# A change to a kernel

A Trainium2 kernel in raw Bass for eight cores. Each change is traced through the code before it is run; then its result is given, and at the end why.

## The reference

~~~python
import math
import jax, jax.numpy as jnp
from jax import lax
import numpy as np
D_MODEL = 1024
BATCH = 8
SEQ = 2048
DEPTH = 2
F32 = jnp.float32
EPS = 1e-6
N_SUB = 3
D_FF = ((8 * D_MODEL // 3 + 127) // 128) * 128
FFN_RES_WEIGHT = 0.5
D_MIX = D_MODEL
POOL_WINDOWS = (2, 4, 8, 16)
N_POOL = len(POOL_WINDOWS)
POOL_WIDTH = D_MIX // 2
POOL_GD = POOL_WIDTH // N_POOL
SGU_WIDTH = D_MIX // 2
SGU_HEADS = 4
SGU_HD = SGU_WIDTH // SGU_HEADS
CHUNK = 128
SSM_WIDTH = D_MIX
SSM_GROUP = 16
SSM_GROUPS = SSM_WIDTH // SSM_GROUP
SSM_STATE = 64
DT_MIN = 1e-3
DT_MAX = 1e-1
N_EVEN = (DEPTH + 1) // 2
N_ODD = DEPTH // 2
kernel_name = 'hybrid_pool_sgu_s5_macaron_adaln'
def rmsnorm(x, g):
    xf = x.astype(F32)
    y = xf * lax.rsqrt(jnp.mean(xf * xf, axis=-1, keepdims=True) + EPS)
    return (y * g.astype(F32)).astype(x.dtype)
def sublayer(x, fn, mod_k, g_pre, g_post, res_weight):
    shift, scale, gate = mod_k[:, 0, None, :], mod_k[:, 1, None, :], mod_k[:, 2, None, :]
    h = rmsnorm(x, g_pre) * (1.0 + scale) + shift
    y = rmsnorm(fn(h), g_post)
    return x + res_weight * gate * y
def swiglu(h, w_in, w_out):
    a, b = jnp.split(h @ w_in, 2, axis=-1)
    return (jax.nn.silu(a) * b) @ w_out
def pool_mixer(a, w_group, ch_scale):
    s_len = a.shape[1]
    cs = jnp.cumsum(a.astype(F32), axis=1)
    pos = jnp.arange(1, s_len + 1, dtype=F32)[None, :, None]
    diffs = []
    for g, w in enumerate(POOL_WINDOWS):
        sl = slice(g * POOL_GD, (g + 1) * POOL_GD)
        c_g = cs[..., sl]
        lagged = jnp.pad(c_g, ((0, 0), (w, 0), (0, 0)))[:, :s_len]
        mean = (c_g - lagged) / jnp.minimum(pos, float(w))
        diffs.append(mean - a[..., sl].astype(F32))
    d = jnp.stack(diffs, axis=2).astype(a.dtype)
    y = jnp.einsum('bsgi,gio->bsgo', d, w_group)
    return y.reshape(a.shape) * ch_scale
def sgu_mixer(z, ln_g, ln_b, w_s, b_s):
    u, v = jnp.split(z, 2, axis=-1)
    bsz, s_len, _ = u.shape
    vf = v.astype(F32).reshape(bsz, s_len, SGU_HEADS, SGU_HD)
    mu = jnp.mean(vf, axis=-1, keepdims=True)
    var = jnp.mean(jnp.square(vf - mu), axis=-1, keepdims=True)
    vn = ((vf - mu) * lax.rsqrt(var + EPS)).reshape(bsz, s_len, SGU_WIDTH) * ln_g + ln_b
    vn = vn.astype(u.dtype).reshape(bsz, s_len // CHUNK, CHUNK, SGU_HEADS, SGU_HD)
    causal = jnp.tril(jnp.ones((CHUNK, CHUNK), dtype=bool))
    w = jnp.where(causal[None], w_s, 0.0)
    s = jnp.einsum('hts,bcshd->bcthd', w, vn) + b_s.T[None, None, :, :, None]
    return u * s.reshape(bsz, s_len, SGU_WIDTH)
def s5_mixer(u, lam_re, lam_im, b_re, b_im, c_re, c_im, d_skip, log_dt, w_glu):
    bsz, s_len, _ = u.shape
    lam = lax.complex(lam_re.astype(F32), lam_im.astype(F32))
    dt = jnp.exp(log_dt.astype(F32))[:, None]
    lam_bar = jnp.exp(lam * dt)
    bmat = lax.complex(b_re.astype(F32), b_im.astype(F32))
    b_bar = ((lam_bar - 1.0) / lam)[..., None] * bmat
    cmat = lax.complex(c_re.astype(F32), c_im.astype(F32))
    uf = u.astype(F32)
    ug = uf.reshape(bsz, s_len, SSM_GROUPS, SSM_GROUP).astype(jnp.complex64)
    bu = jnp.einsum('gpn,bsgn->bsgp', b_bar, ug)
    a_seq = jnp.broadcast_to(lam_bar, (1, s_len) + lam_bar.shape)
    def combine(left, right):
        a_l, x_l = left
        a_r, x_r = right
        return a_r * a_l, a_r * x_l + x_r
    _, states = lax.associative_scan(combine, (a_seq, bu), axis=1)
    y = jnp.einsum('gnp,bsgp->bsgn', cmat, states).real.reshape(bsz, s_len, SSM_WIDTH)
    y = y + d_skip.astype(F32) * uf
    g = jax.nn.gelu(y).astype(u.dtype)
    a, b = jnp.split(g @ w_glu, 2, axis=-1)
    return a * jax.nn.sigmoid(b)
def setup_inputs(seed: int = 0) -> dict:
    key = jax.random.key(seed)
    ks = iter(jax.random.split(key, 32))
    def nrm(shape, scale):
        return jax.random.normal(next(ks), shape, F32) * scale
    D = D_MODEL
    x = nrm((BATCH, SEQ, D), 1.0)
    c = nrm((BATCH, D), 1.0)
    ada_w = nrm((DEPTH, D, N_SUB * 3 * D), 0.5 * D ** -0.5)
    ada_b = nrm((DEPTH, N_SUB * 3 * D), 0.02)
    norm_pre = 1.0 + nrm((DEPTH, N_SUB, D), 0.02)
    norm_post = 1.0 + nrm((DEPTH, N_SUB, D), 0.02)
    ffn_w_in = nrm((DEPTH, 2, D, 2 * D_FF), D ** -0.5)
    ffn_w_out = nrm((DEPTH, 2, D_FF, D), D_FF ** -0.5)
    ab_w_in = nrm((N_EVEN, D, POOL_WIDTH + 2 * SGU_WIDTH), D ** -0.5)
    pool_w = nrm((N_EVEN, N_POOL, POOL_GD, POOL_GD), POOL_GD ** -0.5)
    pool_scale = 1.0 + nrm((N_EVEN, POOL_WIDTH), 0.1)
    sgu_ln_g = 1.0 + nrm((N_EVEN, SGU_WIDTH), 0.02)
    sgu_ln_b = nrm((N_EVEN, SGU_WIDTH), 0.02)
    sgu_w = nrm((N_EVEN, SGU_HEADS, CHUNK, CHUNK), 0.5 * CHUNK ** -0.5)
    sgu_b = 1.0 + nrm((N_EVEN, SGU_HEADS, CHUNK), 0.02)
    ab_w_out = nrm((N_EVEN, POOL_WIDTH + SGU_WIDTH, D), (POOL_WIDTH + SGU_WIDTH) ** -0.5)
    ssm_w_in = nrm((N_ODD, D, SSM_WIDTH), D ** -0.5)
    n_idx = jnp.arange(SSM_STATE, dtype=F32)
    ssm_lam_re = -0.5 + nrm((N_ODD, SSM_GROUPS, SSM_STATE), 0.01)
    ssm_lam_im = jnp.pi * n_idx + nrm((N_ODD, SSM_GROUPS, SSM_STATE), 0.01)
    ssm_b_re = nrm((N_ODD, SSM_GROUPS, SSM_STATE, SSM_GROUP), (2 * SSM_GROUP) ** -0.5)
    ssm_b_im = nrm((N_ODD, SSM_GROUPS, SSM_STATE, SSM_GROUP), (2 * SSM_GROUP) ** -0.5)
    ssm_c_re = nrm((N_ODD, SSM_GROUPS, SSM_GROUP, SSM_STATE), SSM_STATE ** -0.5)
    ssm_c_im = nrm((N_ODD, SSM_GROUPS, SSM_GROUP, SSM_STATE), SSM_STATE ** -0.5)
    ssm_d = nrm((N_ODD, SSM_WIDTH), 1.0)
    ssm_log_dt = jax.random.uniform(next(ks), (N_ODD, SSM_GROUPS), F32,
                                    math.log(DT_MIN), math.log(DT_MAX))
    ssm_w_glu = nrm((N_ODD, SSM_WIDTH, 2 * D), SSM_WIDTH ** -0.5)
    return {'x': x, 'c': c, 'ada_w': ada_w, 'ada_b': ada_b,
            'norm_pre': norm_pre, 'norm_post': norm_post,
            'ffn_w_in': ffn_w_in, 'ffn_w_out': ffn_w_out,
            'ab_w_in': ab_w_in, 'pool_w': pool_w, 'pool_scale': pool_scale,
            'sgu_ln_g': sgu_ln_g, 'sgu_ln_b': sgu_ln_b, 'sgu_w': sgu_w, 'sgu_b': sgu_b,
            'ab_w_out': ab_w_out, 'ssm_w_in': ssm_w_in,
            'ssm_lam_re': ssm_lam_re, 'ssm_lam_im': ssm_lam_im,
            'ssm_b_re': ssm_b_re, 'ssm_b_im': ssm_b_im,
            'ssm_c_re': ssm_c_re, 'ssm_c_im': ssm_c_im,
            'ssm_d': ssm_d, 'ssm_log_dt': ssm_log_dt, 'ssm_w_glu': ssm_w_glu}
def reference(x, c, ada_w, ada_b, norm_pre, norm_post, ffn_w_in, ffn_w_out,
              ab_w_in, pool_w, pool_scale, sgu_ln_g, sgu_ln_b, sgu_w, sgu_b, ab_w_out,
              ssm_w_in, ssm_lam_re, ssm_lam_im, ssm_b_re, ssm_b_im, ssm_c_re, ssm_c_im,
              ssm_d, ssm_log_dt, ssm_w_glu):
    cond = jax.nn.silu(c)
    for l in range(DEPTH):
        mod = (cond @ ada_w[l] + ada_b[l]).reshape(-1, N_SUB, 3, D_MODEL)
        i = l // 2
        x = sublayer(x, lambda h: swiglu(h, ffn_w_in[l, 0], ffn_w_out[l, 0]),
                     mod[:, 0], norm_pre[l, 0], norm_post[l, 0], FFN_RES_WEIGHT)
        if l % 2 == 0:
            def mix(h):
                z = h @ ab_w_in[i]
                y_a = pool_mixer(z[..., :POOL_WIDTH], pool_w[i], pool_scale[i])
                y_b = sgu_mixer(jax.nn.gelu(z[..., POOL_WIDTH:]), sgu_ln_g[i], sgu_ln_b[i],
                                sgu_w[i], sgu_b[i])
                return jnp.concatenate([y_a, y_b], axis=-1) @ ab_w_out[i]
        else:
            def mix(h):
                return s5_mixer(h @ ssm_w_in[i], ssm_lam_re[i], ssm_lam_im[i],
                                ssm_b_re[i], ssm_b_im[i], ssm_c_re[i], ssm_c_im[i],
                                ssm_d[i], ssm_log_dt[i], ssm_w_glu[i])
        x = sublayer(x, mix, mod[:, 1], norm_pre[l, 1], norm_post[l, 1], 1.0)
        x = sublayer(x, lambda h: swiglu(h, ffn_w_in[l, 1], ffn_w_out[l, 1]),
                     mod[:, 2], norm_pre[l, 2], norm_post[l, 2], FFN_RES_WEIGHT)
    return x
~~~

## The kernel

This version passes the check below. Parts that the changes do not touch are left out, as marked.

~~~python
import contextlib
import numpy as np
import concourse.bass as bass
import concourse.mybir as mybir
from concourse.bass_utils import run_bass_kernel_spmd
F32 = mybir.dt.float32
BF16 = mybir.dt.bfloat16
AF = mybir.ActivationFunctionType
ALU = mybir.AluOpType
D = 1024
S = 2048
HS = 1024
DFF = 2816
NM = 22
EPS = 1e-6
ENGS = ("pe", "act", "dve", "pool", "sp")
ORDER = [(0, 0, 0.5), (0, 1, 1.0), (0, 2, 0.5), (1, 0, 0.5), (1, 1, 1.0), (1, 2, 0.5)]
GRAN = 256
SLACK = 700.0
TABLE_SET = {AF.Silu: "silu", AF.Sin: "silu", AF.Ln: "nle", AF.Exp: "nle", AF.Gelu_apprx_tanh: "gelu", AF.Sigmoid: "sig"}
def heap_push(h, item):
    h.append(item)
    i = len(h) - 1
    while i > 0 and h[i] < h[(i - 1) // 2]:
        j = (i - 1) // 2
        h[i], h[j] = h[j], h[i]
        i = j
# ... lines 28 to 43 left out
class View:
    def __init__(self, ap, key, n, space, f32, far=False):
        self.ap, self.key, self.n, self.space, self.f32, self.far = ap, key, n, space, f32, far
class Prog:
    def __init__(self, nc):
        self.nc = nc
        self.ops = []
        self.last_w = {}
        self.readers = {}
        self.chan_last = {}
        self.batch_last = {}
    def granules(self, keys):
        out = []
        for name, lo, hi in keys:
            out.extend((name, g) for g in range(lo // GRAN, (hi + GRAN - 1) // GRAN))
        return out
# ... lines 60 to 93 left out
    def finish_batches(self):
        for o in self.ops:
            extra = set()
            for d in o["deps"]:
                p = self.ops[d]
                if p["chan"] is not None and not (o["chan"] == p["chan"] and o["batch"] == p["batch"]):
                    extra.add(self.batch_last[p["batch"]])
            o["deps"] |= extra
            if o["i"] in o["deps"]:
                raise ValueError("a batch waits for itself")
            if any(d > o["i"] for d in o["deps"]):
                raise ValueError("a batch is split by its reader")
# ... lines 106 to 170 left out
    def emit(self, final_wait_eng="sp"):
# ... lines 172 to 211 left out
        with contextlib.ExitStack() as st:
            esem = {e: st.enter_context(nc.semaphore("s_" + e)) for e in ENGS}
            csem = {c: st.enter_context(nc.semaphore("c_%d" % i)) for i, c in enumerate(total)}
            block = st.enter_context(nc.Block())
            def make(e):
                def body(eng):
                    for o in ops:
                        if o["eng"] != e:
                            continue
                        for key, val in waits[o["i"]]:
                            if key[0] == "chan":
                                eng.wait_ge(csem[key[1]], val)
                            else:
                                eng.wait_ge(esem[key[1]], self.ops[val]["cnt"])
                        inst = o["fn"](eng)
                        if o["chan"] is not None:
# ... lines 228 to 239 left out
class Sb:
    def __init__(self, handle, name, nbytes):
        self.name, self.nbytes = name, nbytes
        self.h = {True: handle, False: handle.bitcast(BF16)}
    def view(self, off, dims, f32, p0, np_):
        sz = 4 if f32 else 2
        if off % sz:
# ... lines 247 to 258 left out
        return View(ap, (self.name, lo * sz * fine, hi * sz * fine), n, "sb", f32, abs(dims[-1][0]) * sz >= 32)
    def f(self, off, dims, p0=0, np_=128):
        return self.view(off, dims, True, p0, np_)
    def b(self, off, dims, p0=0, np_=128):
        return self.view(off, dims, False, p0, np_)
def build():
    nc = bass.Bass("TRN2", target_bir_lowering=False)
    def din(name, shape):
        return nc.dram_tensor(name, list(shape), F32, kind="ExternalInput").ap()
# ... lines 268 to 298 left out
    Ud = [nc.dram_tensor("Ud_scr%d" % p, [8192, 128], BF16, kind="Internal").ap() for p in range(2)]
    Yd = [nc.dram_tensor("Yd_scr%d" % p, [8192, 128], BF16, kind="Internal").ap() for p in range(2)]
    Td = nc.dram_tensor("Td_scr", [128, 8192], BF16, kind="Internal").ap()
    Kd = nc.dram_tensor("Kd_scr", [16, 64 * 240], BF16, kind="Internal").ap()
    Bd = nc.dram_tensor("Bd_scr", [128, 8192], BF16, kind="Internal").ap()
    Cd = nc.dram_tensor("Cd_scr", [128, 8192], BF16, kind="Internal").ap()
    Xs = [nc.dram_tensor("Xs_scr%d" % p, [1024, 1024], F32, kind="Internal").ap() for p in range(2)]
    Ad = nc.dram_tensor("Ad_scr", [128, 672], F32, kind="Internal").ap()
    d_out = nc.dram_tensor("outT", [D, S], F32, kind="ExternalOutput").ap()
    st = contextlib.ExitStack()
    with st:
        def sb(name, nbytes):
            return Sb(st.enter_context(nc.sbuf_tensor(name, [128, nbytes // 4], F32)), name, nbytes)
        NRING = 5
        X = sb("xT_sb", 65536)
        U = sb("Ureg", 45056)
        Y = sb("Yreg", 32768)
        H = [sb("HA", 16384), sb("HB", 16384)]
        RING = sb("ring", NRING * 4096)
        SQ = sb("sqt", 2048)
        RS = sb("rstd", 8192)
        COND = sb("cond", 2048)
        CST = sb("consts", 3840)
        ps_t = st.enter_context(nc.psum_tensor("ps", [128, 4096], F32))
        ps_h = {True: ps_t, False: ps_t.bitcast(BF16)}
        def PS(bank, col=0, dims=((1, 512),), f32=True, p0=0, np_=128):
            w = 4096 if f32 else 8192
            per = w // 8
            ap = bass.AP(ps_h[f32], p0 * w + bank * per + col, [[w, np_]] + [list(d) for d in dims])
            n = 1
            for _, c in dims:
                n *= c
            hi = col + sum(s * (c - 1) for s, c in dims)
            return View(ap, ("ps", bank * GRAN, (bank + hi // per + 1) * GRAN), n, "ps", f32)
        P = Prog(nc)
        def keys(*views):
            return [v.key for v in views if isinstance(v, View)]
        def raw(v):
            return v.ap if isinstance(v, View) else v
        def rw(outs, ins):
            r = keys(*ins)
            return r, keys(*outs) + [k for k in r if k[0] == "ps"]
        def mm(o, l, r, start=True, stop=True, cls=0, after=(), slack=SLACK):
            P.op("pe", lambda e: e.matmul(o.ap, l.ap, r.ap, start=start, stop=stop), reads=keys(l, r), writes=keys(o),
                 cost=max(0.8 * l.n, r.n / 2.4 + 2.2) * (4 if r.f32 else 1), cls=cls, after=after, slack=slack)
        def tr(o, i, ident, cls=-1):
            P.op("pe", lambda e: e.transpose(o.ap, i.ap, ident.ap), reads=keys(i, ident), writes=keys(o), cost=120.0, cls=cls, slack=2500.0)
        def act(o, i, func, bias=0.0, scale=1.0, cls=1, after=()):
            r, w = rw([o], [i, bias, scale])
            c = 186.0 + 0.833 * i.n + (93.0 if isinstance(bias, View) else 0) + (93.0 if isinstance(scale, View) else 0)
            if i.far or o.far:
                c += 0.85 * i.n
            P.op("act", lambda e: e.activation(out=o.ap, in_=i.ap, func=func, bias=raw(bias), scale=raw(scale)),
                 reads=r, writes=w, cost=c, cls=cls, fset=TABLE_SET.get(func), after=after)
        def tt(o, a, b, op, cls=1):
            r, w = rw([o], [a, b])
            P.op("dve", lambda e: e.tensor_tensor(out=o.ap, in0=a.ap, in1=b.ap, op=op), reads=r, writes=w,
                 cost=(a.n * (1.75 if o.far else 1.0) + 151) / 0.96, cls=cls)
        def stt(o, a, s, b, op0, op1, cls=1):
            r, w = rw([o], [a, s, b])
            P.op("dve", lambda e: e.scalar_tensor_tensor(out=o.ap, in0=a.ap, scalar=raw(s), in1=b.ap, op0=op0, op1=op1),
                 reads=r, writes=w, cost=(a.n + 200) / 0.96, cls=cls)
        def ts(o, a, s1, s2, op0, op1=None, cls=1):
            r, w = rw([o], [a, s1, s2])
            if op1 is None:
                fn = lambda e: e.tensor_scalar(out=o.ap, in0=a.ap, scalar1=raw(s1), scalar2=None, op0=op0)
            else:
                fn = lambda e: e.tensor_scalar(out=o.ap, in0=a.ap, scalar1=raw(s1), scalar2=raw(s2), op0=op0, op1=op1)
            P.op("dve", fn, reads=r, writes=w, cost=(a.n / 2 + 151) / 0.96, cls=cls)
        def plus(o, a, b):
            P.op("pool", lambda e: e.tensor_tensor(out=o.ap, in0=a.ap, in1=b.ap, op=ALU.add), reads=keys(a, b), writes=keys(o),
                 cost=250.0 + 2.2 * a.n)
        def cp(o, a, cls=1):
            r, w = rw([o], [a])
            P.op("dve", lambda e: e.tensor_copy(out=o.ap, in_=a.ap), reads=r, writes=w, cost=(a.n / 2 + 151) / 0.96, cls=cls)
        def ms(o, val, cls=1):
            P.op("dve", lambda e: e.memset(o.ap, val), writes=keys(o), cost=(o.n + 100) / 0.96, cls=cls)
        def dma(q, o, i, chan, batch, nbytes, reads=(), writes=(), cls=1, tgt=0.0, after=()):
            P.op(q, lambda e: e.dma_start(out=raw(o), in_=raw(i)), reads=list(reads) + keys(i), writes=list(writes) + keys(o),
                 chan=chan, batch=batch, cost=530.0 if q == "pool" else 400.0, nbytes=nbytes, cls=cls, tgt=tgt, after=after)
        c_off = [0]
        def const(nbytes):
            o = c_off[0]
            c_off[0] += (nbytes + 63) // 64 * 64
            if c_off[0] > CST.nbytes:
                raise ValueError("consts")
            return o
# ... lines 386 to 394 left out
        def own(v, nm, i, n):
            v.key = (nm, i * GRAN, (i + n) * GRAN)
            return v
        def modc(s, i, n=1):
            v = CST.f(o_mod + (s * 24 + i) * 4, [[1, n]])
            return own(v, "mod0", i, n) if s == 0 else v
        def gsc(s, k, n=1):
            v = CST.f(o_gs + (s * 8 + k) * 4, [[1, n]])
            return own(v, "gs0", k, n) if s == 0 else v
        coefc = lambda s, k, n=1: CST.f(o_coef + (s * 8 + k) * 4, [[1, n]])
        x_at = lambda k, t, n=512: X.f((t // HS) * 32768 + k * 4096 + (t % HS) * 4, [[1, n]])
        h_at = lambda p, k, t, n=512: H[p].b(k * 2048 + t * 2, [[1, n]])
        y_at = lambda k, nn, n=512, yb=None: (yb or Y).f(k * 4096 + nn * 2048, [[1, n]])
# ... lines 408 to 410 left out
        def bat():
            batch_n[0] += 1
            return batch_n[0]
        def ring_load(src, n, f32=False, after=()):
            if f32:
                s = NRING - 1
            else:
                s = ring_n[0] % (NRING - 1)
                ring_n[0] += 1
            v = (RING.f if f32 else RING.b)(s * 4096, [[1, n]])
            dma("sp" if f32 else "pool", v, src, ("ring", s, f32), bat(), 128 * n * 4, after=after)
            return s
# ... lines 423 to 427 left out
        def load_x(n, after=()):
            b = bat()
            for k in range(8):
                dma("sp", x_at(k, n * 512), d_x[k * 128:(k + 1) * 128, n * 512:(n + 1) * 512], "x%d" % n, b, 262144, after=after)
        load_x(0)
        act(SQ.b(0, [[1, 1024]], 0, 1), crow, AF.Silu)
        for half in range(2):
            mm(PS(2 + half), CST.b(o_ones, [[1, 128]], 0, 1), SQ.b(half * 1024, [[1, 512]], 0, 1))
            act(COND.b(half * 1024, [[1, 512]]), PS(2 + half), AF.Copy, scale=1024.0)
        def mod_tile(s, mt, slot_view):
            l, sub, _ = ORDER[s]
            o = modc(s, mt)
            P.op("dve", lambda e: e.scalar_tensor_tensor(out=slot_view.ap, in0=slot_view.ap, scalar=1.0, in1=COND.b(0, [[1, 1024]]).ap,
                                                         op0=ALU.mult, op1=ALU.mult, accum_out=o.ap),
                 reads=keys(slot_view, COND.b(0, [[1, 1024]])), writes=keys(slot_view, o), cost=1400.0, cls=0, after=mark[7:8])
        def mod_fin(s, which):
            l, sub, rw_ = ORDER[s]
            ab = lambda lo, n: CST.f(o_adab + (l * 72 + sub * 24 + lo) * 4, [[1, n]])
            np_ = lambda o: CST.f(o + (l * 24 + sub * 8) * 4, [[1, 8]])
            if which == 0:
                tt(modc(s, 0, 16), modc(s, 0, 16), ab(0, 16), ALU.add)
                stt(gsc(s, 0, 8), modc(s, 8, 8), 1.0, np_(o_npre), ALU.add, ALU.mult)
            else:
                tt(modc(s, 16, 8), modc(s, 16, 8), ab(16, 8), ALU.add)
                stt(coefc(s, 0, 8), modc(s, 16, 8), float(rw_), np_(o_npost), ALU.mult, ALU.mult)
# ... lines 453 to 479 left out
        def mod_feed(rate):
            mod_acc[0] += rate
            while mod_queue and (mod_acc[0] >= 1.0 or mod_queue[0][1] in ("a", "b")):
                s_, mt = mod_queue.pop(0)
                if mt == "a":
# ... lines 485 to 487 left out
                else:
                    l, sub, _ = ORDER[s_]
                    slot = ring_load(d_ada[l, sub * 24 + mt], 1024, f32=True)
                    mod_tile(s_, mt, RING.f(slot * 4096, [[1, 1024]]))
                    mod_acc[0] -= 1.0
        def mod_need(s_, part):
            while (s_, part) in mod_queue:
                mod_acc[0] = max(mod_acc[0], 0.0)
                mod_feed(1.0)
        sq_n = [0]
        PRE_CHAIN = ()
        POST_CHAIN = ((5, 0), (0, 0), (0, 1), (2, 0), (2, 1), (3, 0), (3, 1), (5, 1))
        def stat_to(chain, i, acc, n=512):
            if chain and i == 0:
                return acc
            sq_n[0] += 1
            return SQ.b((sq_n[0] % 2) * 1024, [[1, n]])
        def stat(chain, i, bank, acc, q, slack=SLACK, after=()):
            if not chain or i >= 6:
                if chain and i == 6:
                    plus(q, acc, q)
                mm(bank, ones, q, start=(i == (6 if chain else 0)), stop=(i == 7), cls=-1, slack=slack if not chain or slack > SLACK else 4000.0, after=after)
            elif i > 0:
                plus(acc, acc, q)
        ncls = [1]
        def pre_norm(s, p, yb=None):
            mod_need(s, "a")
            for nn in range(2):
                pre_stats(s, p, nn)
            for nn in range(2):
                pre_rstd(nn)
            for nn in range(2):
                pre_h(s, p, nn, yb)
        def pre_stats(s, p, nn, slot=None, after=()):
            chain = (s, p) in PRE_CHAIN
            acc = RS.f(4096, [[1, 512]])
            for k in range(8):
                q = acc if chain and k == 0 else (RS.b(6144 + (k % 2) * 1024, [[1, 512]]) if slot is None else slot(k))
                act(q, x_at(k, p * HS + nn * 512), AF.Square, after=after, cls=ncls[0])
                stat(chain, k, PS(6 + nn), acc, q, after=after)
        def pre_rstd(nn):
            r = RS.f(4096 + nn * 2048, [[1, 512]])
            act(r, PS(6 + nn), AF.Ln, bias=EPS)
            act(r, r, AF.Exp, scale=-0.5, cls=-2)
        def pre_h(s, p, nn, yb=None, share=False):
            r = RS.f(4096 + nn * 2048, [[1, 512]])
            for k in range(8):
                tt(y_at(k, nn, yb=yb), x_at(k, p * HS + nn * 512), r, ALU.mult, cls=ncls[0])
                if share and k % 2:
                    ts(h_at(p, k, nn * 512), y_at(k, nn, yb=yb), gsc(s, k), modc(s, k), ALU.mult, ALU.add, cls=0)
                    continue
                act(h_at(p, k, nn * 512), y_at(k, nn, yb=yb), AF.Identity, bias=modc(s, k), scale=gsc(s, k), cls=ncls[0])
        def post_norm(s, p, perm=False, store=False, yb=None, blocks=((0, 512, 0), (512, 512, 1))):
            mod_need(s, "b")
            r2 = {}
            for t, n, bk in blocks:
                r2[t] = RS.f(t * 4, [[1, n]])
                act(r2[t], PS(4 + bk, 0, [[1, n]]), AF.Ln, bias=EPS)
                act(r2[t], r2[t], AF.Exp, scale=-0.5, cls=-2)
            for t, n, bk in blocks:
                for k in range(8):
                    y = (yb or Y).f(k * 4096 + t * 4, [[1, n]])
                    stt(y, y, coefc(s, k), r2[t], ALU.mult, ALU.mult, cls=ncls[0])
                    if perm:
                        xv = X.f(p * 32768 + k * 4096 + t // 128 * 4, [[1, 4], [8, 128]])
                        tt(xv, xv, (yb or Y).f(k * 4096 + t * 4, [[128, 4], [1, 128]]), ALU.add)
                    else:
                        xv = x_at(k, p * HS + t, n)
                        tt(xv, xv, y, ALU.add, cls=ncls[0])
                    if store:
                        dma("sp", d_out[k * 128:(k + 1) * 128, p * HS + t:p * HS + t + n], xv, ("out", p), 0, 512 * n,
                            writes=[("out", (k * 8 + p * 4 + t // 256) * GRAN, (k * 8 + p * 4 + (t + n) // 256) * GRAN)])
        def half_norm(s, p, s2, p2, nn, yb=None):
            post_norm(s, p, yb=yb, blocks=((nn * 512, 512, nn),))
            pre_stats(s2, p2, nn)
            pre_rstd(nn)
        def evac(bank, j, nn, chain=False, yb=None, on_act=False, sums=None):
            y = y_at(j, nn, yb=yb)
            act(y, PS(bank), AF.Copy, cls=0)
            acc = (sums or RS).f((16384 if sums else 0) + nn * 2048, [[1, 512]])
            q = stat_to(chain, j, acc)
            if on_act:
                act(q, PS(bank), AF.Square, cls=0)
            else:
                tt(q, PS(bank), y, ALU.mult, cls=0)
            stat(chain, j, PS(4 + nn), acc, q)
        last = [None]
        def win(s, p, feed, lo=0, hi=NM):
            l, sub, _ = ORDER[s]
            f = 0 if sub == 0 else 1
            if s == 0 and p == 0 and lo == 0:
                slots = [ring_load(d_win[l, f, m], 2048, after=[ada_dma[(9, 12)[m]] if m < 2 else x1_dma[0]]) for m in range(4)]
                for i, (m, nn) in enumerate(((0, 0), (1, 0), (2, 0), (0, 1), (1, 1), (3, 0), (2, 1), (3, 1))):
                    pa = (i % 2) * 2
                    if i == 2:
                        pre_stats(0, 0, 1, slot=lambda k: U.b(36864 + k * 1024, [[1, 512]]), after=[last[0], mark[1] - 1])
                        pre_rstd(1)
                        pre_h(0, 0, 1)
                    for which, bank in ((0, pa), (1, pa + 1)):
                        for k in range(8):
                            mm(PS(bank), rb(slots[m], k * 256 + which * 128), h_at(p, k, nn * 512), start=(k == 0), stop=(k == 7))
                    last[0] = len(P.ops) - 1
                    act(u_at(m, nn), PS(pa), AF.Silu, cls=0)
                    tt(u_at(m, nn), PS(pa + 1), u_at(m, nn), ALU.mult, cls=0)
                    mark.append(len(P.ops) - 1)
                return
            for m in range(lo, hi):
                slot = ring_load(d_win[l, f, m], 2048)
                for nn in range(2):
                    pa, pb = nn * 2, nn * 2 + 1
                    for which, bank in ((0, pa), (1, pb)):
                        for k in range(8):
                            mm(PS(bank), rb(slot, k * 256 + which * 128), h_at(p, k, nn * 512), start=(k == 0), stop=(k == 7))
                    act(u_at(m, nn), PS(pa), AF.Silu, cls=0)
                    tt(u_at(m, nn), PS(pb), u_at(m, nn), ALU.mult, cls=0)
                mod_feed(feed)
        def wout(s, p, feed, each=None, mid=None, js=range(8), sums=None):
            l, sub, _ = ORDER[s]
            f = 0 if sub == 0 else 1
            for j in js:
                base = (j % 2) * 2
                for half in range(2):
                    slot = ring_load(d_wout[l, f, j, :, half * 1408:(half + 1) * 1408], 1408)
                    for nn in range(2):
                        for kk in range(11):
                            m = half * 11 + kk
                            mm(PS(base + nn), rb(slot, kk * 128), u_at(m, nn), start=(m == 0), stop=(m == NM - 1))
                    if mid is not None and half == 0:
                        mid(j * 2, 2 - base)
                for nn in range(2):
                    evac(base + nn, j, nn, (s, p) in POST_CHAIN, sums=sums)
                if each is not None:
                    each(j, [len(P.ops) - 2])
                if mid is not None:
                    mid(j * 2 + 1, base)
                mod_feed(feed)
        place = lambda i: (H[0], i * 2816) if i < 5 else (X, (i - 5) * 2816)
        def load_last(i, after):
            buf, off = place(i)
            dma("pool", buf.b(off, [[1, 1408]]), d_wout[1, 1, i // 2, :, i % 2 * 1408:(i % 2 + 1) * 1408], ("wl", i), bat(), 720896, after=after)
        def wout_last(s, p):
            cnt = 0
            for t, n, bk in ((0, 512, 0), (512, 256, 1), (768, 256, 2)):
                bk = 4 + bk
                for j in range(8):
                    bank = cnt % 4
                    cnt += 1
                    for m in range(NM):
                        buf, off = place(j * 2 + m // 11)
                        mm(PS(bank, 0, [[1, n]]), buf.b(off + (m % 11) * 256, [[1, 128]]), U.b(m * 2048 + t * 2, [[1, n]]), start=(m == 0), stop=(m == NM - 1))
                    y = Y.f(j * 4096 + t * 4, [[1, n]])
                    act(y, PS(bank, 0, [[1, n]]), AF.Copy, cls=0)
                    acc = RS.f(t * 4, [[1, n]])
                    q = stat_to((s, p) in POST_CHAIN, j, acc, n)
                    tt(q, PS(bank, 0, [[1, n]]), y, ALU.mult, cls=0)
                    if t == 0 and j < 6:
                        load_last(10 + j, [len(P.ops) - 1])
                    stat((s, p) in POST_CHAIN, j, PS(bk, 0, [[1, n]]), acc, q, slack=SLACK + 1.0)
                post_norm(s, p, store=True, blocks=((t, n, bk - 4),))
        PI = float(np.pi)
        def s5_setup():
            b1 = bat()
            so = {}
            off = [0]
            def alloc(nm, nbytes):
                so[nm] = off[0]
                off[0] += (nbytes + 255) // 256 * 256
            for nm in ("lamre", "lamim", "dt", "ar", "ai", "mag", "s2", "sn", "cs", "Lr", "Li", "nr", "den", "qr", "qi", "t0", "t1"):
                alloc(nm, 128)
            alloc("pw", 2304)
# ... lines 658 to 669 left out
            HB = H[1]
# ... lines 671 to 677 left out
            def t_(o, a, b, op):
                tt(o, a, b, op, **ce)
# ... lines 680 to 704 left out
            def cmul(orr, oi, ar_, ai_, br_, bi_, t, o):
                t_(t, ai_, bi_, ALU.mult)
                t_(o, ar_, br_, ALU.mult)
                t_(orr, o, t, ALU.subtract)
                t_(t, ai_, br_, ALU.mult)
                t_(o, ar_, bi_, ALU.mult)
                t_(oi, o, t, ALU.add)
# ... lines 712 to 791 left out
        HA, HB_ = H[0], H[1]
        M_V = [(X, 0), (Y, 0)]
        M_YC = [(X, 16384), (HA, 0)]
        M_W = [(HB_, 0), (U, 32768)]
        M_C = [(HB_, 8192), (U, 40704)]
        M_BN = [(HB_, 12288), (U, 32768 + 6912)]
        def at(m, p, off, dims, f32=False):
            r, o = m[p]
            return (r.f if f32 else r.b)(o + off, dims)
# ... lines 801 to 820 left out
        def mixer0_copy():
            dma("sp", at(M_C, 1, 0, [[1, 1024]], True), at(M_C, 0, 0, [[1, 1024]], True), "m0c", bat(), 524288)
        own_w = {"v": (Y, 16384, d_abv), "p": (X, 8192, d_abp), "u": (Y, 24576, d_abu)}
        pair = [0]
        def mixer0_weights(nm, i):
            r, o, src = own_w[nm]
            dma("pool", r.b(o + i * 4096, [[1, 2048]]), src[i], ("mw", nm, i), bat(), 1048576)
        m_slots = {}
        def weights(p, nm, i, off, n):
            if p == 0:
                r, o, _ = own_w[nm]
                return r.b(o + i * 4096 + off * 2, [[1, n]])
            return rb(m_slots[nm, i], off, n)
        def need(p, nm, i):
            if p == 1 and (nm, i) not in m_slots:
                m_slots[nm, i] = ring_load(own_w[nm][2][i], 2048)
        def abin_v(p, tcs):
            need(p, "v", 0)
            need(p, "v", 1)
            for tc in tcs:
                bank = tc % 4 if p else pair[0] + tc % 2
                for k in range(8):
                    mm(PS(bank), h_at(p, k, tc * 128, 128), weights(p, "v", k // 4, (k % 4) * 512, 512), start=(k == 0), stop=(k == 7))
                act(at(M_V, p, tc * 2048, [[1, 512]], True), PS(bank), AF.Gelu_apprx_tanh, cls=0)
                for hd in range(4):
                    v = at(M_V, p, tc * 2048 + hd * 512, [[1, 128]], True)
                    bn = at(M_BN, p, (tc * 4 + hd) * 24, [[1, 6]], True)
                    P.op("dve", lambda e, v=v, bn=bn: e.bn_stats(out=bn.ap, in_=v.ap), reads=keys(v), writes=keys(bn), cost=292.0)
# ... lines 849 to 865 left out
        def pool_mm(p, g, nn, dst):
            need(p, "p", g // 2)
            bank = (g % 2) * 2 + nn if p else pair[0] + nn
            for k in range(8):
                mm(PS(bank), weights(p, "p", g // 2, k * 256 + (g % 2) * 128, 128), h_at(p, k, nn * 512), start=(k == 0), stop=(k == 7))
            act(dst, PS(bank), AF.Copy, cls=0)
        def pool_out(p, g, nn, cur, a, fix=False):
            w = (2, 4, 8, 16)[g]
            d = lambda n: at(M_W, p, 6912 if p == 0 else 4608, [[1, n]])
            stt(d(512), cur(0, 512), 1.0 / w, a(0, 512), ALU.mult, ALU.subtract, cls=p)
            if fix:
                f = cur(0, w - 1)
                tt(f, f, CST.f(o_inv, [[1, w - 1]]), ALU.mult)
                tt(d(w - 1), f, a(0, w - 1), ALU.subtract)
            mm(PS(6 + nn), poolw(p, g), d(512), cls=-1)
            act(yc(p, g, nn * 512), PS(6 + nn), AF.Identity, scale=pscale(g), cls=0)
# ... lines 882 to 920 left out
        def abin_u(p, gs):
            for g in gs:
                need(p, "u", g // 2)
                for nn in range(2):
                    bank = (g % 2) * 2 + nn if p else pair[0] + nn
                    for k in range(8):
                        mm(PS(bank), weights(p, "u", g // 2, k * 256 + (g % 2) * 128, 128), h_at(p, k, nn * 512), start=(k == 0), stop=(k == 7))
                    act(yc(p, 4 + g, nn * 512), PS(bank), AF.Gelu_apprx_tanh, cls=0)
        def sgu(p, hds=range(4)):
            for hd in hds:
                for nn in range(2):
                    bank = 6 + nn
                    for q in range(4):
                        mm(PS(bank, q * 128, [[1, 128]]), vhat(p, nn * 4 + q, hd), wm(p, hd), cls=-1)
                    stt(PS(bank, 0, [[128, 4], [1, 128]]), PS(bank, 0, [[128, 4], [1, 128]]), lng(hd),
                        at(M_C, p, hd * 512, [[0, 4], [1, 128]], True), ALU.mult, ALU.add, cls=p)
                    o = yc(p, 4 + hd, nn * 512)
                    tt(o, PS(bank), o, ALU.mult, cls=p)
        a_slot = [None]
        def about(p, yb, feed):
            for j in range(8):
                if j % 2 == 0:
# ... lines 943 to 951 left out
                mod_feed(feed)
        def about_sums(yb):
            for nn in range(2):
                for j in range(8):
                    sq_n[0] += 1
                    q = SQ.b((sq_n[0] % 2) * 1024, [[1, 512]])
                    act(q, y_at(j, nn, yb=yb), AF.Square)
                    mm(PS(4 + nn), ones, q, start=(j == 0), stop=(j == 7), cls=-1)
        o_T, o_B, o_C, o_At = 0, 4096, 8192, 12288
        o_tmp, o_xb, o_u8 = 16384, 20480, 24576
        def ssm_in(p):
            R, base, slots = (Y, 0, 8) if p == 0 else (U, 32768, 5)
            uv = Ud[p].rearrange("(m j q) c -> m q j c", j=8, q=128)
            for mt in range(8):
                if mt % 2 == 0:
                    slot = ring_load(d_ssmin[mt // 2], 2048)
                us = base + (mt % slots) * 2048
                for nn in range(2):
                    bank = (mt % 2) * 2 + nn
                    for k in range(8):
                        mm(PS(bank), rb(slot, k * 256 + (mt % 2) * 128), h_at(p, k, nn * 512), start=(k == 0), stop=(k == 7))
                    act(R.b(us + nn * 128, [[128, 8], [1, 64]]), PS(bank, 0, [[1, 8], [8, 64]]), AF.Copy, cls=0)
                dma("sp", uv[mt], R.b(us, [[128, 8], [1, 128]]), ("ud", mt), bat(), 262144,
                    writes=[("Ud%d" % p, mt * GRAN, (mt + 1) * GRAN)])
        spill_b = [None]
        def spill(p, ks=range(8), after=()):
            if ks[0] == 0:
                spill_b[0] = bat()
            b = spill_b[0]
            for k in ks:
                dma("sp", Xs[p][k * 128:(k + 1) * 128, :], X.f(p * 32768 + k * 4096, [[1, 1024]]), "spill", b, 524288, after=after,
                    writes=[("Xs", (p * 8 + k) * GRAN, (p * 8 + k + 1) * GRAN)])
        def reload(p, ks=range(8), after=()):
            for k in ks:
                dma("sp", X.f(p * 32768 + k * 4096, [[1, 1024]]), Xs[p][k * 128:(k + 1) * 128, :], ("rel", k), bat(), 524288, after=after,
                    reads=[("Xs", (p * 8 + k) * GRAN, (p * 8 + k + 1) * GRAN)])
        def s5(p):
            HT = H[p]
# ... lines 990 to 995 left out
            def load(blk):
                dma("sp", X.b(o_u8 + (blk % 2) * 4096, [[1024, 2], [1, 1024]]), uv[:, blk * 2:(blk + 1) * 2, :],
                    ("u8", blk % 2), bat(), 524288, reads=[("Ud%d" % p, blk * 2 * GRAN, (blk + 1) * 2 * GRAN)])
                dma("sp", HT.b(o_B, [[1, 2048]]), Bd[:, blk * 2048:(blk + 1) * 2048], "tb", bat(), 524288, reads=[("Bd", blk * 2 * GRAN, (blk * 2 + 2) * GRAN)])
            def sphase(blk):
                xo = (blk % 2) * 8192
                for pp in range(8):
                    bank = 4 + (pp // 2) % 2
                    for im in range(2):
                        for g2 in range(2):
                            mm(PS(bank, (pp % 2) * 256 + im * 128, [[1, 128]], p0=g2 * 64, np_=64),
                               HT.b(o_B + ((pp * 2 + im) * 128 + g2 * 64) * 2, [[1, 64]]), u8(blk, pp * 2 + g2), cls=-1)
                    if pp % 2 == 1:
                        for q in range(2):
                            act(X.f(xo + (pp - 1 + q) * 4, [[8, 2], [16, 128]]), PS(bank, q * 256, [[128, 2], [1, 128]]), AF.Copy)
            def scan(blk):
                xo = (blk % 2) * 8192
                def aw(lev, w, n):
                    o = o_At + (lev * 96 + w * 32 + blk * 8) * 4
                    if w == 0:
                        return HT.f(o, [[0, n], [0, 2], [1, 8]])
                    return HT.f(o, [[0, n], [32, 2], [1, 8]])
                def step(lev, dst, src, srcs, n):
                    t1 = X.f(o_tmp, [[16, n], [8, 2], [1, 8]])
                    t2 = X.f(o_tmp + 2048, [[16, n], [8, 2], [1, 8]])
                    tt(t1, aw(lev, 0, n), src, ALU.mult, cls=2)
                    tt(t2, aw(lev, 1, n), srcs, ALU.mult, cls=2)
                    f = lambda o: X.f(o, [[1, 16 * n]])
                    tt(f(o_tmp), f(o_tmp), f(o_tmp + 2048), ALU.add, cls=2)
                    tt(dst, dst, t1, ALU.add, cls=2)
                xs = lambda c, st_, n: X.f(xo + c * 64, [[16 * st_, n], [8, 2], [1, 8]])
                xw = lambda c, st_, n: X.f(xo + c * 64 + 32, [[16 * st_, n], [-8, 2], [1, 8]])
                def level(lev, dst, src, n):
                    d2 = 2 << lev
                    for lo in range(0, n, 32):
                        c = min(32, n - lo)
                        step(lev, xs(dst + lo * d2, d2, c), xs(src + lo * d2, d2, c), xw(src + lo * d2, d2, c), c)
# ... lines 1033 to 1046 left out
            def yphase(blk):
# ... lines 1048 to 1052 left out
                for q in range(2):
                    for i in range(4):
                        for g2 in range(2):
                            gl = (q * 4 + i) * 2 + g2
                            o = PS(7 - g2 - 2 * (top and q), i * 128, [[1, 128]])
                            p0 = g2 * 64
                            mm(o, HT.b(o_T + gl * 256, [[1, 128]]), u8(blk, gl), start=True, stop=False, cls=-1, slack=late)
                            for im in range(2):
                                mm(o, HT.b(o_C + (gl // 2) * 512 + im * 256, [[1, 128]], p0, 64), X.b(o_xb + (gl // 2) * 512 + im * 256, [[1, 128]], p0, 64),
                                   start=False, stop=(im == 1), cls=-1, slack=late)
                    for g2 in range(2):
                        act(X.b(ys + (q * 8 + g2) * 256, [[256, 4], [1, 128]]), PS(7 - g2 - 2 * (top and q)), AF.Gelu_apprx_tanh)
                    if top:
                        dma("sp", yv[:, blk * 2 + q, :], X.b(ys + q * 2048, [[1, 1024]]), ("yl", q), bat(), 262144,
                            writes=[("Yd%d" % p, (blk * 2 + q) * GRAN, (blk * 2 + q + 1) * GRAN)])
                        y_end[0] = len(P.ops) - 1
                if top:
                    return
                dma("sp", yv[:, blk * 2:(blk + 1) * 2, :], X.b(ys, [[1024, 2], [1, 1024]]), ("yd", blk % 2), bat(), 524288,
                    writes=[("Yd%d" % p, blk * 2 * GRAN, (blk * 2 + 2) * GRAN)])
            load(0)
            sphase(0)
            for blk in range(4):
                if blk < 3:
                    load(blk + 1)
                    sphase(blk + 1)
                scan(blk)
                yphase(blk)
        y_end = [0]
        def load_g(p):
            gv = Yd[p].rearrange("(m j q) c -> m q j c", j=8, q=128)
            for k in range(8):
                dma("sp", H[0].b(k * 2048, [[128, 8], [1, 128]]), gv[k], ("g", k), bat(), 262144,
                    reads=[("Yd%d" % p, k * GRAN, (k + 1) * GRAN)])
                P.ops[-1]["order"].add(y_end[0])
        def glu(yb, each=None, chain=False):
            for j2 in range(8):
                slot = ring_load(d_glu[j2], 2048)
                for nn in range(2):
                    pa, pb = nn * 2, nn * 2 + 1
                    for which, bank in ((0, pa), (1, pb)):
                        for k in range(8):
                            mm(PS(bank), rb(slot, k * 256 + which * 128), H[0].b(k * 2048 + nn * 1024, [[1, 512]]), start=(k == 0), stop=(k == 7))
                    y = y_at(j2, nn, yb=yb)
                    act(y, PS(pb), AF.Sigmoid, cls=0)
                    tt(y, PS(pa), y, ALU.mult, cls=0)
                    acc = RS.f(nn * 2048, [[1, 512]])
                    q = stat_to(chain, j2, acc)
                    act(q, y, AF.Square, cls=0)
                    if each is not None and nn == 1:
                        each(j2, [len(P.ops) - 1])
                    stat(chain, j2, PS(4 + nn), acc, q)
        pre_stats(0, 0, 0)
        pre_rstd(0)
        pre_h(0, 0, 0)
        win(0, 0, 0.5, 0, 4)
        s5_setup()
        load_x(2, [mark[2]])
        load_x(3, [mark[4]])
        pre_norm(0, 1)
        win(0, 0, 0.6, 4, NM)
        wout(0, 0, 1.0)
        post_norm(0, 0)
        pre_norm(1, 0)
        for m in range(NM):
            win(0, 1, 1.0 if m < 5 else 0.25, m, m + 1)
            if 8 <= m < 16:
                spill(0, [m - 8], [len(P.ops) - 1])
            if m in (12, 14):
                mixer0_weights("v", m // 2 - 6)
            if m in (17, 19):
                mixer0_weights("u", (m - 17) // 2)
        mixer0_prep()
# ... lines 1126 to 1131 left out
        def mid(i, base):
            pair[0] = base
            between[i]()
        wout(0, 1, 1.5, mid=mid)
        mixer0_copy()
        ncls[0] = 0
        mod_need(1, "a")
        for nn in range(2):
            half_norm(0, 1, 1, 1, nn)
            pre_h(1, 1, nn)
        ncls[0] = 1
        reload(0, range(4))
        about(0, U, 1.0)
# ... lines 1145 to 1148 left out
        for nn in range(2):
            half_norm(1, 0, 2, 0, nn, yb=U)
        abin_u(1, range(4))
        for g in range(4):
            for nn in range(2):
                pool_mm(1, g, nn, Y.f(16384 + g * 4096 + nn * 2048, [[1, 512]]))
        H.reverse()
        pre_h(2, 0, 0, yb=U, share=True)
        pre_h(2, 0, 1, yb=U)
        v_norm(1)
        for m in range(NM):
# ... lines 1160 to 1163 left out
            if m == 10:
                about(1, None, 0.0)
                post_norm(1, 1)
                pre_norm(2, 1)
        wout(2, 0, 0.6)
        win(2, 1, 1.0)
        post_norm(2, 0)
        pre_norm(3, 0)
        wout(2, 1, 0.6)
        win(3, 0, 1.0)
        post_norm(2, 1)
        pre_norm(3, 1)
        wout(3, 0, 0.6)
        post_norm(3, 0)
        pre_norm(4, 0)
        for m in range(9):
            win(3, 1, 0.0, m, m + 1)
            if m < 8:
                spill(0, [m], [len(P.ops) - 1])
            mod_feed(1.0)
        ssm_in(0)
        s5(0)
        win(3, 1, 1.0, 9, NM)
        wout(3, 1, 0.0)
        post_norm(3, 1)
        pre_norm(4, 1)
        load_g(0)
        glu(U, lambda j, a: reload(0, [j], a))
        ssm_in(1)
        post_norm(4, 0, perm=True, yb=U)
        spill(0)
        pre_norm(5, 0)
        s5(1)
        win(5, 0, 1.0)
        wout(5, 0, 0.0, js=range(1), sums=RING)
        load_g(1)
        glu(X, chain=True)
        post_norm(4, 1, perm=True, yb=X)
        pre_norm(5, 1, yb=X)
        wout(5, 0, 0.0, lambda j, a: reload(0, [0, 1] if j == 1 else [j], a), js=range(1, 8), sums=RING)
        post_norm(5, 0, store=True)
        for m in range(NM):
            win(5, 1, 0.0, m, m + 1)
            if m % 2 == 0 and m >= 2:
                load_last((m - 2) // 2, [len(P.ops) - 1])
        wout_last(5, 1)
        P.finish_batches()
        P.schedule()
        P.emit()
    return nc
def prep_shared(inp):
    f = np.float32
    out = {}
    aw = np.asarray(inp["ada_w"], f)
    out["ada_r"] = np.ascontiguousarray(aw.reshape(2, 1024, 72, 128).transpose(0, 2, 3, 1))
    out["adab_r"] = np.ascontiguousarray(np.asarray(inp["ada_b"], f).reshape(2, 72, 128).transpose(2, 0, 1))
    out["npre_r"] = np.ascontiguousarray(np.asarray(inp["norm_pre"], f).reshape(2, 3, 8, 128).transpose(3, 0, 1, 2))
    out["npost_r"] = np.ascontiguousarray(np.asarray(inp["norm_post"], f).reshape(2, 3, 8, 128).transpose(3, 0, 1, 2))
    wi = np.asarray(inp["ffn_w_in"], f)
    wi = wi.reshape(2, 2, 8, 128, 2, NM, 128)
    out["win_r"] = np.ascontiguousarray(wi.transpose(0, 1, 5, 3, 2, 4, 6)).reshape(2, 2, NM, 128, 2048)
    wo = np.asarray(inp["ffn_w_out"], f).reshape(2, 2, NM, 128, 8, 128)
    out["wout_r"] = np.ascontiguousarray(wo.transpose(0, 1, 4, 3, 2, 5)).reshape(2, 2, 8, 128, NM * 128)
    ab = np.ascontiguousarray(np.asarray(inp["ab_w_in"], f)[0].reshape(8, 128, 6, 256).transpose(2, 1, 0, 3)).reshape(6, 128, 2048)
    out["abp_r"] = np.ascontiguousarray(ab[0:2])
# ... lines 1229 to 1258 left out
_NC_CACHE = {}
def kernel(**inp):
    if 0 not in _NC_CACHE:
        _NC_CACHE[0] = build()
    nc = _NC_CACHE[0]
# ... lines 1264 to 1276 left out
~~~

## The check

Each version is built for the chip and then run in the instruction-level simulator with its race detector on. The run must end, and the outputs must be finite and agree with the reference within bounds. A version can fail by a data race, a semaphore race, a deadlock, NaN or inf, wrong values, a read of memory that it has not written, or a refusal by the build. The simulator fills memory that was never written with NaN and refuses most reads of bytes that still belong to an earlier tile. The race detector takes semaphore waits and drains, with what follows from them, as order. Queue order serves between TensorE's matmuls and transposes, except in the row-tile case below; on another engine it does not order a compute instruction's write after an earlier compute instruction's read, whatever the distance. It also counts as data races, when nothing orders them, two engines on one PSUM bank and 32-partition quadrant, reads included; two matmuls from different row tiles of one tiling mode into one bank and quadrant; and two Pool instructions in which different Q7 cores both read or both write the same 16 partitions, the cores being counted from each operand's start partition. A wait on an engine's compute instruction covers its earlier compute instructions. Most reads of SBUF or PSUM bytes last written under another tensor's name are refused, padding included.

## Change 1, to the kernel above

~~~diff
--- before.py
+++ after.py
@@ -537,28 +537,29 @@
                     ts(h_at(p, k, nn * 512), y_at(k, nn, yb=yb), gsc(s, k), modc(s, k), ALU.mult, ALU.add, cls=0)
                     continue
                 act(h_at(p, k, nn * 512), y_at(k, nn, yb=yb), AF.Identity, bias=modc(s, k), scale=gsc(s, k), cls=ncls[0])
-        def post_norm(s, p, perm=False, store=False, yb=None, blocks=((0, 512, 0), (512, 512, 1))):
+        def post_norm(s, p, streams=None, store=False, yb=None, blocks=((0, 512, 0), (512, 512, 1))):
             mod_need(s, "b")
             r2 = {}
+            if streams:
+                for bk in range(2):
+                    act(tokens(RS, 0, bk), PS(4 + bk, 0, [[128, 4], [1, 128]]), AF.Ln, bias=EPS)
             for t, n, bk in blocks:
                 r2[t] = RS.f(t * 4, [[1, n]])
-                act(r2[t], PS(4 + bk, 0, [[1, n]]), AF.Ln, bias=EPS)
-                act(r2[t], r2[t], AF.Exp, scale=-0.5, cls=-2)
+                if streams is None:
+                    act(r2[t], PS(4 + bk, 0, [[1, n]]), AF.Ln, bias=EPS)
+                if streams is not False:
+                    act(r2[t], r2[t], AF.Exp, scale=-0.5, cls=-2)
             for t, n, bk in blocks:
                 for k in range(8):
                     y = (yb or Y).f(k * 4096 + t * 4, [[1, n]])
                     stt(y, y, coefc(s, k), r2[t], ALU.mult, ALU.mult, cls=ncls[0])
-                    if perm:
-                        xv = X.f(p * 32768 + k * 4096 + t // 128 * 4, [[1, 4], [8, 128]])
-                        tt(xv, xv, (yb or Y).f(k * 4096 + t * 4, [[128, 4], [1, 128]]), ALU.add)
-                    else:
-                        xv = x_at(k, p * HS + t, n)
-                        tt(xv, xv, y, ALU.add, cls=ncls[0])
+                    xv = x_at(k, p * HS + t, n)
+                    tt(xv, xv, y, ALU.add, cls=ncls[0])
                     if store:
                         dma("sp", d_out[k * 128:(k + 1) * 128, p * HS + t:p * HS + t + n], xv, ("out", p), 0, 512 * n,
                             writes=[("out", (k * 8 + p * 4 + t // 256) * GRAN, (k * 8 + p * 4 + (t + n) // 256) * GRAN)])
-        def half_norm(s, p, s2, p2, nn, yb=None):
-            post_norm(s, p, yb=yb, blocks=((nn * 512, 512, nn),))
+        def half_norm(s, p, s2, p2, nn, yb=None, streams=None):
+            post_norm(s, p, yb=yb, streams=streams, blocks=((nn * 512, 512, nn),))
             pre_stats(s2, p2, nn)
             pre_rstd(nn)
         def evac(bank, j, nn, chain=False, yb=None, on_act=False, sums=None):
@@ -1085,6 +1086,10 @@
                 dma("sp", H[0].b(k * 2048, [[128, 8], [1, 128]]), gv[k], ("g", k), bat(), 262144,
                     reads=[("Yd%d" % p, k * GRAN, (k + 1) * GRAN)])
                 P.ops[-1]["order"].add(y_end[0])
+        def tokens(buf, off, nn):
+            v = buf.f(off + nn * 16, [[1, 4], [8, 128]])
+            v.key = (v.key[0], off, off + 4096)
+            return v
         def glu(yb, each=None, chain=False):
             for j2 in range(8):
                 slot = ring_load(d_glu[j2], 2048)
@@ -1093,9 +1098,10 @@
                     for which, bank in ((0, pa), (1, pb)):
                         for k in range(8):
                             mm(PS(bank), rb(slot, k * 256 + which * 128), H[0].b(k * 2048 + nn * 1024, [[1, 512]]), start=(k == 0), stop=(k == 7))
-                    y = y_at(j2, nn, yb=yb)
-                    act(y, PS(pb), AF.Sigmoid, cls=0)
-                    tt(y, PS(pa), y, ALU.mult, cls=0)
+                    gate = RS.f(4096 + nn * 2048, [[128, 4], [1, 128]])
+                    act(RS.f(4096 + nn * 2048, [[1, 512]]), PS(pb), AF.Sigmoid, cls=0)
+                    y = tokens(yb, j2 * 4096, nn)
+                    tt(y, PS(pa, 0, [[128, 4], [1, 128]]), gate, ALU.mult, cls=0)
                     acc = RS.f(nn * 2048, [[1, 512]])
                     q = stat_to(chain, j2, acc)
                     act(q, y, AF.Square, cls=0)
@@ -1190,15 +1196,16 @@
         load_g(0)
         glu(U, lambda j, a: reload(0, [j], a))
         ssm_in(1)
-        post_norm(4, 0, perm=True, yb=U)
+        for nn in range(2):
+            half_norm(4, 0, 5, 0, nn, yb=U, streams=nn == 0)
+            pre_h(5, 0, nn)
         spill(0)
-        pre_norm(5, 0)
         s5(1)
         win(5, 0, 1.0)
         wout(5, 0, 0.0, js=range(1), sums=RING)
         load_g(1)
         glu(X, chain=True)
-        post_norm(4, 1, perm=True, yb=X)
+        post_norm(4, 1, streams=True, yb=X)
         pre_norm(5, 1, yb=X)
         wout(5, 0, 0.0, lambda j, a: reload(0, [0, 1] if j == 1 else [j], a), js=range(1, 8), sums=RING)
         post_norm(5, 0, store=True)
~~~

### Trace

1. The diff, in order.
   - `post_norm`: `perm` becomes `streams`. A true value runs two Ln from banks 4 and 5 into `tokens(RS, 0, bk)`. Ln per block runs only for `streams is None`, and Exp per block only for `streams is not False`. The strided `xv` add goes.
   - `half_norm` passes `streams` on.
   - `tokens`: a strided fp32 view with a widened key.
   - `glu`: sigmoid goes to RS 4096 + nn*2048, and the product goes to `tokens(yb, j2 * 4096, nn)`.
   - Main sequence: `post_norm(4, 0, perm=True)` plus `pre_norm(5, 0)` become two `half_norm` and `pre_h` calls. `spill(0)` now follows them. Then `post_norm(4, 1, streams=True, yb=X)`.

2. Does `tokens` name the right columns? `load_g` lays out H[0] as column j*128 + c, and the old add sent column (i, c) of half nn to element nn*4 + i + 8c (offset `t // 128 * 4` bytes, which is 16 for t = 512). `tokens` starts at off + nn*16 with `[[1, 4], [8, 128]]`. First trip nn=0, i=0, c=0: element 0. Middle, nn=0, i=3, c=64: 515. Last, nn=1, i=3, c=127: 4+3+1016 = 1023. The two halves cover 0 to 1023 once each, in the old order.

3. Is the widened key safe? `v.key = (v.key[0], off, off + 4096)` covers byte 0 to 4095 from off, and the last element touched ends at 4096. Offsets j2*4096 are multiples of GRAN 256. The nn=0 and nn=1 writes are therefore ordered more strictly than needed, and every later plain read of either half overlaps both writers. No hidden access arises.

4. Is each new operand legal?
   - `tt(y, PS(pa, 0, [[128, 4], [1, 128]]), gate, ALU.mult)` has three [128, 4, 128] shapes and one PSUM input; the Trainium skill (PSUM) allows VectorE at most one tensor input from PSUM.
   - `act(q, y, AF.Square)` pairs a 512-run with a 4x128 view. `yphase` does an activation from a flat `PS(...)` into `[[256, 4], [1, 128]]`, with equal element counts, so that form is built already.
   - Ln from 4x128 PSUM to 4x128 fp32 SBUF matches in shape. `tokens` is defined later in `build` than `post_norm` but before any call that needs it, so the closure resolves.

5. Does the new gate buffer collide? RS 4096 to 8191 also holds the pre-norm `r` and the squares at `RS.b(6144 + ...)`. Its last reader before `glu(U)` is `pre_h` of `pre_norm(4, 1)`; both sides carry RS keys, so program order gives the dependency. For `glu(X, chain=True)` the accumulators sit at RS 0 to 4095, apart from the gate, while the open sums of `wout(5, 0)` sit in RING at 16384. For each nn, sigmoid writes and the product reads the same 2048 bytes, and the j2+1 write waits for that read. No overlap is left.

6. Square sums: does the order of q agree with the Ln remap? q is written in iteration order (i, c), so bank 4+nn holds sums in the permuted column order. `tokens(RS, 0, bk)` scatters bank bk to tokens bk*4 + i + 8c. After both Ln instructions, RS 0 to 4095 holds ln(mean square + EPS) in token order. Token 600 has 600 mod 8 = 0, so its value came from bank 4, which is why both banks are needed at once.

7. `post_norm(4, 1, streams=True, yb=X)`: default blocks are t=0 and t=512. Both Ln run first. In the block loop `streams is None` is false and `streams is not False` is true, so Exp runs on RS 0 to 2047 and on RS 2048 to 4095. Both halves become rstd. `y` is at X 0 to 32767, `xv` at X 32768 onward. This call is sound.

8. The split call, trip nn=0: `streams=nn == 0` gives True, with blocks `((0, 512, 0),)`. Both Ln write RS 0 to 4095. The loop has only t=0, so Exp covers `RS.f(0, [[1, 512]])`, bytes 0 to 2047. Bytes 2048 to 4095 remain logarithms. Tokens 0 to 511 are normalised properly.

9. Trip nn=1: `streams` is the value False, and blocks are `((512, 512, 1),)`. Does anything turn RS 2048 to 4095 into rstd? The leading `if streams:` is skipped, `if streams is None:` is skipped, and `if streams is not False:` is also skipped. Between the two trips stand `pre_stats(5, 0, 0)`, `pre_rstd(0)` and `pre_h(5, 0, 0)`, which write RS at 4096 and above, Y, H[0] and banks 6 and 7. Thus `stt(y, y, coefc(s, k), r2[t], ALU.mult, ALU.mult)` multiplies by ln(ms + EPS) where (ms + EPS)^-0.5 belongs.

10. Is the size of that error within reach of a tolerance? For ms = 0.1 the factor is -2.3 against 3.2: opposite sign. At ms = 1 it is 0 against 1. The two factors agree only near one value of ms, about 1.76 or above where ln is positive (ln 2 = 0.69 against 0.71), and ms varies by token. The product enters `x` at weight 1.0 through the gate for 512 of every 2048 tokens, in all eight channel blocks, and passes through sublayer 5 into `outT`. Every value stays finite: ln of a positive number plus EPS is finite, and `pre_stats` recomputes a positive mean square.

11. The removed `pre_norm(5, 0)` also held `mod_need(s, "a")`. Could `gsc(5, k)` be unwritten? Printed feeds up to here add 12.8 + 8 + 9.25 + 12 + 8 for the early calls, then 4.8 + 22 + 4.8 + 22 + 4.8 + 9 + 13 after the mixer: about 130, plus whatever the omitted lines of the m loop feed. Sublayer 5 part "a" ends at tile 136 of 144, less any of sublayer 0's tiles loaded outside the queue. The queue's construction and part of `mod_feed` are left out, so this stays unproved, though the count points to completion.

12. Does spilling after `pre_h` change data? `spill(0)` reads X 0 to 32767 after the adds, and `pre_h` only reads X. `glu(X)` overwrites it later under X keys that follow the spill. Bank 6 and 7 use precedes `s5(1)` in program order. H[0] is rewritten after the last `glu(U)` matmul by key. Nothing unordered appears.

13. Weighing: the missing Exp in step 9 is met on every schedule and depends on no omitted line. It gives finite, wrong factors for tokens 512 to 1023. The only competing doubt, step 11, is unlikely by count. No race, build refusal or unwritten read follows from the printed lines. The expected outcome is a completed run whose outputs disagree with the reference.

Verdict before the run: it gives wrong values (chance of passing: 4 in 100).

### Result

The version gave wrong values.

~~~text
output 0 (8, 2048, 1024): relative error 2.338e-01 (under 2e-2 is asked for); farthest at (7, 787, 401): 2.248502731323242 for -5.867779731750488
~~~

## Trying a fix

Step 9 found it. The run agrees: relative error 2.338e-01 against 2e-2, farthest at (7, 787, 401), and token 787 lies in 512 to 1023, the block of trip nn=1. `if streams is not False:` is the line at fault; Exp must run for every block.

~~~diff
--- before.py
+++ after.py
@@ -548,6 +548,5 @@
                 if streams is None:
                     act(r2[t], PS(4 + bk, 0, [[1, n]]), AF.Ln, bias=EPS)
-                if streams is not False:
-                    act(r2[t], r2[t], AF.Exp, scale=-0.5, cls=-2)
+                act(r2[t], r2[t], AF.Exp, scale=-0.5, cls=-2)
             for t, n, bk in blocks:
                 for k in range(8):
~~~

Trip nn=0 takes Exp of RS 0 to 2047 and trip nn=1 of RS 2048 to 4095, once each; nothing between the trips writes the second range. `post_norm(4, 1, streams=True, yb=X)` and the plain calls keep their instructions. The one added activation carries RS keys, so its order follows. Finite outputs speak against an unwritten `gsc(5, k)`. A small permutation slip hidden by the larger error is the remaining risk, and steps 2 and 6 argue against it. Chance of passing: 94 in 100.

The patched version passed the check.

The pass confirms that the missing Exp on the second block was the fault and that no permutation slip large enough to fail the check stood behind it; it does not test the doubt of step 11 apart from this one path, and the patched version was not run on a chip. The patch cures the fault. It gives up nothing of the change, and no other printed place needs mending.

## Why change 1 failed

The deciding rule comes from the code: rstd is exp(-0.5 ln(ms + EPS)), computed in place, so every block needs exactly one Exp after its Ln. Before the change one loop body ran both activations on each block, so no block could get one without the other.

A chip executing the failing version's instructions would compute the same wrong factor, so it would be harmed too (not run).

The trace in hindsight. The forecast was right, by the right cause. Step 9 decided it, with step 8 showing that the first Exp covers only bytes 0 to 2047.

Step 10 is false in "about 1.76": ln 1.76 is 0.57 against 0.75; the factors meet near 2.02. Its conclusion stands.

Step 9 is false in one detail, "banks 6 and 7": the three calls between the trips have nn = 0, and of them only `pre_stats` writes `PS(6 + nn)`, so only bank 6 is written there. Its conclusion about RS 2048 to 4095 holds.

Step 11 is false in "12.8": `win(0, 0, 0.5, 0, 4)` takes the branch that returns before `mod_feed`, so the first term is 18 × 0.6 = 10.8, and the printed feeds total 128.45, not 130.45.

Step 11 also rested on the omitted queue and loop lines. The patched version has the same calls without that `mod_need(5, "a")` before the first `pre_h(5, 0, nn)`, so its pass settles that doubt, and those of steps 4, 5 and 12, for this check.

To carry over. When a multi-step in-place computation (here Ln, then Exp) is split over calls by a three-valued flag, run each flag value and list which bytes each stage covers; every half must receive every stage exactly once.
